# A change to a kernel

A Trainium2 kernel in Tile. Each change is traced through the code before it is run; then its result is given, and at the end why.

## The inputs

From the reference program:

~~~python
D_MODEL = 1024
BATCH = 1
SEQ = 128
DEPTH = 2
DEC_BATCH = 1
DEC_SEQ = 256
PAST_LEN = 128
GRID_W = 64
MIX_WIDTH = D_MODEL
A_WIDTH = MIX_WIDTH // 2
A_HEADS = 4
A_V_DIM = A_WIDTH // A_HEADS
A_QK_DIM = A_V_DIM // 2
B_WIDTH = MIX_WIDTH // 4
C_WIDTH = MIX_WIDTH - A_WIDTH - B_WIDTH
C_GROUPS = 4
C_GROUP_DIM = C_WIDTH // C_GROUPS
CHUNK = 128
CONV_W = 3
D_FF = 4 * D_MODEL
Q_BLOCK = 128
ROPE_BASE = 10000.0
ROPE_AXIS_DIM = A_QK_DIM // 2
IN_WIDTH = 3 * A_WIDTH + 3 * B_WIDTH + 2 * C_WIDTH
EPS = 1e-6
kernel_name = 'hybrid_diffattn_conv_chunkmlp_prefix_dit'
_drawn_inputs = setup_inputs
def setup_inputs(seed: int = 0) -> dict:
    key = jax.random.key(seed)
    ks = jax.random.split(key, 24)
    n = lambda k, s, sc: jax.random.normal(k, s, jnp.float32) * sc
    return {
        'x_prompt': n(ks[0], (BATCH, SEQ, D_MODEL), 1.0),
        'x_sample': n(ks[1], (DEC_BATCH, DEC_SEQ, D_MODEL), 1.0),
        'cache_k': n(ks[2], (DEC_BATCH, DEPTH, PAST_LEN, A_HEADS, 2 * A_QK_DIM), 1.0),
        'cache_v': n(ks[3], (DEC_BATCH, DEPTH, PAST_LEN, A_HEADS, A_V_DIM), 1.0),
        'c': n(ks[4], (DEC_BATCH, D_MODEL), 1.0),
        'c_ctx': n(ks[5], (D_MODEL,), 1.0),
        'w_mod': n(ks[6], (DEPTH, D_MODEL, 6 * D_MODEL), 0.5 * D_MODEL ** -0.5),
        'b_mod': n(ks[7], (DEPTH, 6 * D_MODEL), 0.02),
        'norm_mix': 1.0 + n(ks[8], (DEPTH, D_MODEL), 0.02),
        'norm_mlp': 1.0 + n(ks[9], (DEPTH, D_MODEL), 0.02),
        'w_in': n(ks[10], (DEPTH, D_MODEL, IN_WIDTH), D_MODEL ** -0.5),
        'lam_q1': n(ks[11], (DEPTH, A_QK_DIM), 0.1),
        'lam_k1': n(ks[12], (DEPTH, A_QK_DIM), 0.1),
        'lam_q2': n(ks[13], (DEPTH, A_QK_DIM), 0.1),
        'lam_k2': n(ks[14], (DEPTH, A_QK_DIM), 0.1),
        'subln': 1.0 + n(ks[15], (DEPTH, A_V_DIM), 0.02),
        'conv_w': n(ks[16], (DEPTH, CONV_W, B_WIDTH), CONV_W ** -0.5),
        'conv_b': n(ks[17], (DEPTH, B_WIDTH), 0.02),
        'w_s': n(ks[18], (DEPTH, C_GROUPS, CHUNK, CHUNK), CHUNK ** -0.5),
        'b_s': 1.0 + n(ks[19], (DEPTH, C_GROUPS, CHUNK), 0.02),
        'w_out': n(ks[20], (DEPTH, MIX_WIDTH, D_MODEL), MIX_WIDTH ** -0.5),
        'w_up': n(ks[21], (DEPTH, D_MODEL, D_FF), D_MODEL ** -0.5),
        'w_down': n(ks[22], (DEPTH, D_FF, D_MODEL), D_FF ** -0.5),
        'norm_final': 1.0 + n(ks[23], (D_MODEL,), 0.02),
    }
def setup_inputs(seed=0):
    import zlib
    import numpy as np
    out = dict(_drawn_inputs(seed))
    spreads = {}
    factors = {'norm_mix': 2.843,
     'norm_mlp': 4.576,
     'lam_q1': 6.32,
     'lam_k1': 6.1,
     'lam_q2': 7.442,
     'lam_k2': 8.0,
     'subln': 64.0,
     'conv_b': 24.869,
     'b_s': 25.344,
     'norm_final': 8.447,
     'cache_k': 8.0,
     'cache_v': 8.0}
    for name, (base, spread) in spreads.items():
        noise = np.random.default_rng([zlib.crc32(name.encode()), seed]).standard_normal(out[name].shape)
        drawn = base * np.exp(spread * noise) if base else spread * noise
        out[name] = __import__('jax').numpy.asarray(drawn.astype(out[name].dtype))
    for name, factor in factors.items():
        out[name] = (out[name] * factor).astype(out[name].dtype)
    return out
~~~

## The kernel

This version passes the check below.

~~~python
import heapq
import math
from contextlib import ExitStack
import concourse.bass as bass
import concourse.tile as tile
from concourse import mybir
from concourse._compat import with_exitstack
F32 = mybir.dt.float32
F32R = mybir.dt.float32r
AF = mybir.ActivationFunctionType
ALU = mybir.AluOpType
AX = mybir.AxisListType
P = 128
DM = 1024
KT = DM // P
DEPTH = 2
TP = 128
TS = 256
T = TP + TS
NH = 4
GRID_W = 64
EPS = 1e-6
FT = 4 * DM // P
HALF = FT // 2
NPRE = (3, 2)
PARTS = 4
WAIT = {
    "sums_up": (8, 7),
    "sums_down": (5, 0),
    "hid0": (1, 1),
    "hid1": (3, 3),
    "later": (4, 4),
    "later2": (4, 6),
    "spread": (2, 0),
    "final": (4, 3, 3, 3),
    "rstd": (3, 9),
    "at0": (1, 1),
    "at1": (2, 1),
    "at2": (3, 3),
    "at3": (2, 2),
    "at4": (5, 5),
    "at5": (1, 3),
    "at6": (4, 2),
    "at7": (2, 2),
    "at8": (2, 2),
    "at9": (2, 2),
    "at10": (3, 4),
    "at11": (1, 1),
    "at12": (1, 1),
    "k0": (1, 1),
    "k1": (5, 5),
    "k2": (1, 3),
    "q0": (1, 1),
    "q1": (5, 6),
    "q2": (1, 2),
    "fh0": (14, 14),
    "fh1": (2, 5),
    "fh2": (2, 2),
    "fh3": (5, 5),
    "cv0": (1, 3),
    "cv1": (2, 2),
    "cv2": (2, 3),
    "cm0": (1, 1),
    "sy": (2, 2),
    "normed": (3, 3),
    "wait_normed": (1, 12),
    "mix": (4, 4),
    "heads": (4, 1),
    "mods": (5, 0),
    "mods0": (2, 0),
    "sums": (7, 0),
    "sums0": (58, 0),
    "unit0": (24, 24),
    "head": (24, 24),
    "late": (0, 5),
    "unit": (8, 8),
}
GROUPS = ((0, 0, TP), (1, TP, T))
S_BMOD, S_NMIX, S_NMLP, S_SUBLN, S_CW, S_CB = 0, 48, 56, 64, 65, 71
S_LAYER = 73
S_FINAL = DEPTH * S_LAYER
S_ALL = S_FINAL + KT
Q0, K0, V0, GB0, GC0, XI0, U0, VS0 = 0, 512, 1024, 1536, 1792, 2048, 2304, 2560
TE = T + 2
@with_exitstack
def dit_kernel(ctx, tc, xT, cT, wmod, wmodT, wall, ck, cv, ws, lam, bs_in, small, rope, ident_in, yT, kT_out, v_out):
    nc = tc.nc
    const = ctx.enter_context(tc.tile_pool(name="const", bufs=1))
    wpool = ctx.enter_context(tc.tile_pool(name="wpool", bufs=1))
    work = ctx.enter_context(tc.tile_pool(name="work", bufs=2))
    ps = ctx.enter_context(tc.tile_pool(name="ps", bufs=1, space=bass.MemoryType.PSUM))
    ET = mybir.EngineType
    ctx.enter_context(tc.manual_schedule(engines={ET.PE, ET.Activation, ET.DVE, ET.Pool}))
    mm = nc.tensor.matmul
    ahead = wpool.tile([P, 1024], F32, tag="raw", name="raw", bufs=6)
    nc.sync.dma_start(ahead, wmod[0, 0])
    c_sb = const.tile([P, KT, 2], F32, name="c_sb")
    nc.sync.dma_start(c_sb, cT)
    ident = const.tile([P, P], F32, name="ident")
    x = const.tile([P, KT, T], F32, name="x")
    sm = const.tile([P, S_ALL], F32, name="sm")
    bs = const.tile([P, DEPTH, 2, P], F32, name="bs")
    rp = const.tile([P, 2, TS], F32, name="rp")
    ones_d = const.tile([P, P], F32, name="ones_d")
    nc.vector.memset(ones_d, 1.0 / DM)
    sel = const.tile([P, 2], F32, name="sel")
    sh = const.tile([P, KT, 32], F32, name="sh")
    nc.vector.memset(sh, 0.0)
    nc.scalar.preload_act_table_set("natural_log_exp_and_others")
    sct = const.tile([P, KT, 32], F32, name="sct")
    nc.vector.memset(sct, 0.0)
    se = const.tile([P, KT, 2], F32, name="se")
    nc.scalar.activation(se, c_sb, AF.Exp, scale=-1.0)
    nc.vector.tensor_scalar_add(se, se, 1.0)
    nc.vector.reciprocal(se, se)
    nc.vector.tensor_mul(sct[:, :, 0:2], c_sb, se)
    queue = []
    clock = [0, 0]
    def start(gen, delay=0):
        clock[1] += 1
        heapq.heappush(queue, (clock[0] + delay, clock[1], gen))
    def step():
        _, _, gen = heapq.heappop(queue)
        wait = next(gen, None)
        if wait is not None:
            start(gen, wait)
    def go(gen):
        wait = next(gen, None)
        if wait is not None:
            start(gen, wait)
    def tick(n=1):
        for _ in range(n):
            clock[0] += 1
            while queue and queue[0][0] <= clock[0]:
                step()
    def drain():
        while queue:
            clock[0] = max(clock[0], queue[0][0])
            step()
    def once(f, *args):
        f(*args)
        yield from ()
    def steps(gen, n, every):
        for i in range(n):
            next(gen, None)
            if i < n - 1:
                yield every
    ready = []
    state = {"chunk": 0}
    def raw_chunk(src):
        r = wpool.tile([P, 1024], F32, tag="raw", name="raw", bufs=6)
        nc.sync.dma_start(r, src)
        return r
    def refill(r=None):
        i = state["chunk"]
        if i == wall.shape[0]:
            return
        state["chunk"] = i + 1
        if r is None:
            r = raw_chunk(wall[i])
        hi = wpool.tile([P, 1024], F32R, tag="whi", name="whi", bufs=4)
        lo = wpool.tile([P, 1024], F32R, tag="wlo", name="wlo", bufs=4)
        ready.append((hi, lo))
        nc.scalar.copy(hi, r)
        yield 2
        nc.vector.tensor_sub(lo, r, hi.bitcast(F32))
    def chunk():
        return ready.pop(0)
    def acc_tile(name="acc"):
        return ps.tile([P, 512], F32, tag="acc", name=name, bufs=4)
    def misc_tile(name="misc"):
        return ps.tile([P, 512], F32, tag="misc", name=name, bufs=3)
    def temp(name):
        return work.tile([P, T], F32, name=name, tag="tA", bufs=4)
    def mm3(out, w, a, wsl, asl, first, last):
        (wh, wl), (ah, al) = w, a
        mm(out, wh[wsl], ah[asl], start=first, stop=False)
        mm(out, wh[wsl], al[asl], start=False, stop=False)
        mm(out, wl[wsl], ah[asl], start=False, stop=last)
    modv = [const.tile([P, 6, KT, 2], F32, name=f"modv{d}") for d in range(DEPTH)]
    amix = [const.tile([P, KT, 2], F32, name=f"amix{d}") for d in range(DEPTH)]
    amlp = [const.tile([P, KT, 2], F32, name=f"amlp{d}") for d in range(DEPTH)]
    def mod_done(d, v, base, dts=slice(0, KT)):
        def column(o):
            c = sm[:, d * S_LAYER + o + dts.start : d * S_LAYER + o + dts.stop]
            return c.unsqueeze(2).to_broadcast([P, dts.stop - dts.start, 2])
        nc.vector.tensor_add(modv[d][:, v, dts], base[:, dts], column(S_BMOD + v * KT))
        if v in (1, 4):
            nc.vector.scalar_tensor_tensor(
                (amix if v == 1 else amlp)[d][:, dts],
                modv[d][:, v, dts],
                1.0,
                column(S_NMIX if v == 1 else S_NMLP),
                ALU.add,
                ALU.mult,
            )
    def mod_products():
        for i, (d, v) in enumerate(MOD_PE):
            pm = ps.tile([P, 256], F32, tag="mod", name="pm", bufs=1)
            tr = work.tile([P, KT, 32], F32, name="tr", tag="rtmp", bufs=1)
            n = per = PARTS if i == 0 else 1
            width = 256 // n
            for f in range(n):
                own = slice(f * width, f * width + width)
                for q in range(KT // per):
                    w = ahead if (i, f, q) == (0, 0, 0) else raw_chunk(wmod[i, f * KT // per + q])
                    for k in range(per):
                        kt = q * per + k
                        for j in range(4):
                            mm(
                                pm[32 * j : 32 * j + 32, own],
                                sct[:, kt, :],
                                w[:, (4 * k + j) * width : (4 * k + j + 1) * width],
                                start=(kt == 0),
                                stop=(kt == KT - 1),
                            )
                    yield
                dts = slice(f * KT // n, (f + 1) * KT // n)
                nc.vector.transpose(tr[:, dts].rearrange("p a b -> p (a b)"), pm[:, own])
                mod_done(d, v, tr[:, :, 0:2], dts)
                yield
    hh = const.tile([P, KT, TE], F32R, name="hh")
    hl = const.tile([P, KT, TE], F32R, name="hl")
    cb = const.tile([P, 2, DM], F32, name="cb")
    rows = const.tile([P, 256], F32R, name="rows")
    pick = const.tile([P, 4, 2], F32R, name="pick")
    def spread_silu():
        part = work.tile([P, 2, KT, 32], F32, name="part", tag="e")
        hr = work.tile([P, KT, 2], F32R, name="hr", bufs=1)
        nc.gpsimd.memset(part[:, 0], 0.0)
        nc.scalar.copy(hr, sct[:, :, 0:2])
        nc.vector.tensor_copy(part[:, 0, :, 0:2], hr.bitcast(F32))
        nc.vector.tensor_sub(part[:, 0, :, 2:4], sct[:, :, 0:2], hr.bitcast(F32))
        nc.vector.transpose(*(part[:, i].rearrange("p a b -> p (a b)") for i in (1, 0)))
        nc.scalar.copy(rows, part[:, 1].rearrange("p a b -> p (a b)"))
        ident4 = ident.rearrange("p (j g) -> p j g", j=4)
        nc.vector.tensor_add(pick, ident4[:, :, 0:2], ident4[:, :, 2:4])
        nc.vector.reduce_sum(sel, ident.rearrange("p (j g) -> p g j", j=4)[:, 0:2], axis=AX.X)
        yield
        for g in range(2):
            out = cb[:, g].rearrange("p (k j c) -> p j k c", k=KT, j=4)
            for j in (0, 2):
                pb = misc_tile("pb")
                for i in range(2):
                    mm(pb[:, 256 * i : 256 * i + 256], pick[:, j + i, g : g + 1].to_broadcast([P, P]), rows, start=True, stop=True)
                nc.scalar.copy(out[:, j : j + 2], pb.rearrange("p (j k c) -> p j k c", j=2, k=KT))
                yield
    def mod_sums():
        for i, (d, v) in enumerate(MOD_DVE):
            mr = work.tile([P, KT, 2], F32, name="mr", bufs=2)
            for dt in range(KT):
                w = raw_chunk(wmodT[i, dt])
                for g in range(2):
                    junk = work.tile([P, DM], mybir.dt.bfloat16, name="junk", bufs=1)
                    nc.vector.scalar_tensor_tensor(
                        junk, w, 1.0, cb[:, g], ALU.mult, ALU.mult, accum_out=mr[:, dt, g : g + 1]
                    )
                    if (dt, g) == (KT - 1, 1):
                        mod_done(d, v, mr)
                    yield
    products = mod_products()
    sums = mod_sums()
    stat = {}
    def stat_tile(dt, eng=nc.gpsimd):
        sq = temp("sq")
        nc.scalar.activation(sq, x[:, dt, :], AF.Square)
        if dt == 0:
            stat["sq0"] = sq
        elif dt == 1:
            stat["acc"] = work.tile([P, T], F32, name="sacc", bufs=1)
            nc.vector.scalar_tensor_tensor(stat["acc"], stat["sq0"], 8.0 * EPS, sq, ALU.add, ALU.add)
        else:
            eng.tensor_add(stat["acc"], stat["acc"], sq)
    def rsqrt_refined(y, a, ms):
        nc.vector.tensor_mul(a, y, y)
        nc.vector.scalar_tensor_tensor(a, a, -0.5, ms, ALU.mult, ALU.mult)
        nc.vector.scalar_tensor_tensor(y, a, 1.5, y, ALU.add, ALU.mult)
    def rstd_of_x():
        pm = misc_tile("pstat")
        mm(pm[:, 0:T], ones_d, stat["acc"], start=True, stop=True)
        y = stat["rstd"] = work.tile([P, T], F32, name="rstd", bufs=1)
        yield 2
        nc.scalar.activation(y, pm[:, 0:T], AF.Ln)
        nc.scalar.activation(y, y, AF.Exp, scale=-0.5)
        yield 2
        a = work.tile([P, T], F32, name="rtmp", tag="rtmp", bufs=1)
        rsqrt_refined(y, a, pm[:, 0:T])
    def normed(scale, shift, every):
        def times(dt):
            t = temp("t")
            for g, a, b in GROUPS:
                nc.vector.scalar_tensor_tensor(
                    t[:, a:b], x[:, dt, a:b], scale[:, dt, g : g + 1], stat["rstd"][:, a:b], ALU.mult, ALU.mult
                )
            return t
        t = times(0)
        for dt in range(KT):
            for g, a, b in GROUPS:
                nc.scalar.activation(hh[:, dt, a:b], t[:, a:b], AF.Identity, bias=shift[:, dt, g : g + 1])
            ahead = times(dt + 1) if dt + 1 < KT else None
            for g, a, b in GROUPS:
                nc.vector.scalar_tensor_tensor(
                    hl[:, dt, a:b], t[:, a:b], shift[:, dt, g : g + 1], hh[:, dt, a:b].bitcast(F32),
                    ALU.add, ALU.subtract,
                )
            t = ahead
            if dt + 1 < KT:
                yield every
    def scaled_high(dt, scale):
        for g, a, b in GROUPS:
            nc.scalar.activation(hh[:, dt, a:b], x[:, dt, a:b], AF.Identity, scale=scale[:, dt, g : g + 1])
    def scaled_low(dt, scale):
        for g, a, b in GROUPS:
            nc.vector.scalar_tensor_tensor(
                hl[:, dt, a:b], x[:, dt, a:b], scale[:, dt, g : g + 1], hh[:, dt, a:b].bitcast(F32),
                ALU.mult, ALU.subtract,
            )
    def shift_columns(shift):
        nc.scalar.copy(hh[:, :, T:TE], shift)
        nc.vector.tensor_sub(hl[:, :, T:TE], shift, hh[:, :, T:TE].bitcast(F32))
    def residual(dt, pacc, gate):
        for g, a, b in GROUPS:
            nc.vector.scalar_tensor_tensor(
                x[:, dt, a:b], pacc[:, a:b], gate[:, dt, g : g + 1], x[:, dt, a:b], ALU.mult, ALU.add
            )
    def final_scale(dt, cols=slice(0, T)):
        xs = x[:, dt, cols]
        nc.scalar.activation(xs, xs, AF.Identity, scale=sm[:, S_FINAL + dt : S_FINAL + dt + 1])
    def finish_x(dt, pacc, gate, scale, last=False):
        residual(dt, pacc, gate)
        if scale is not None:
            yield 1
            scaled_high(dt, scale)
            yield 1
            scaled_low(dt, scale)
            stat_tile(dt)
        elif last:
            yield 1
            stat_tile(dt)
            final_scale(dt)
    def proj_tiles(a, n=1, cols=T, name="acc", order=tuple(range(KT)), later=0, make=acc_tile):
        w = [chunk() for _ in range(n)]
        pt = [make(name) for _ in range(n)]
        for i0, kt in enumerate(order):
            for i in range(n):
                mm3(pt[i][:, 0:cols], w[i], a, (slice(None), slice(kt * P, kt * P + P)),
                    (slice(None), kt, slice(0, cols)), i0 == 0, i0 == KT - 1)
                tick()
        for _ in range(n):
            start(refill(), later) if later else go(refill())
        return pt if n > 1 else pt[0]
    def proj_tokens(a, width):
        n = 512 // width
        acc = [acc_tile("nat") for _ in range(-(-3 // n))]
        out = [acc[i // n][:, i % n * width : (i % n + 1) * width] for i in range(3)]
        per = 1024 // width
        for c in range(KT // per):
            wh, wl = chunk()
            for i in range(per):
                kt = c * per + i
                cols = slice(i * width, i * width + width)
                for tt in range(T // P):
                    ah = a[0][:, kt, tt * P : tt * P + P]
                    al = a[1][:, kt, tt * P : tt * P + P]
                    o = out[tt]
                    mm(o, ah, wh[:, cols], start=(kt == 0 and tt % n == 0), stop=False)
                    mm(o, ah, wl[:, cols], start=False, stop=False)
                    mm(o, al, wh[:, cols], start=False, stop=(kt == KT - 1 and (tt % n == n - 1 or tt == 2)))
                    if width == 512 or tt < 2:
                        tick(1 if tt < 2 else 2)
            go(refill())
        return out
    def shift_products(raws, bias, t0, t1):
        n = t1 - t0
        pb = misc_tile("psh")
        for r in range(2):
            for j in range(4):
                kt = 4 * r + j
                mm(pb[32 * j : 32 * j + 32, 0 : n * P], sh[:, kt, :], raws[:, t0:t1, kt * P : kt * P + P],
                   start=(r == 0), stop=(r == 1))
        yield 2
        sb = work.tile([P, 512], F32, name="shb", tag="e")
        nc.scalar.copy(sb[:, 0 : n * P], pb[:, 0 : n * P])
        yield 2
        po = misc_tile("psb")
        for i in range(n):
            mm(po[:, 2 * i : 2 * i + 2], sb[:, i * P : i * P + P], sel, start=True, stop=True)
        yield 2
        nc.vector.tensor_copy(bias[:, t0:t1], po[:, 0 : 2 * n].rearrange("p (i g) -> p i g", g=2))
    z = const.tile([P, T + 3], F32, name="z")
    nc.gpsimd.memset(z, 0.0)
    ZSEG = ((0, TP, 1), (TP, T, 2))
    KSEG = ((0, 0, TP, 0), (1, TP, T, 2 * TP))
    neg_lam = const.tile([P, DEPTH], F32, name="neg_lam")
    subg = const.tile([P, DEPTH], F32, name="subg")
    def lambdas(d):
        li = 0.8 - 0.6 * math.exp(-0.3 * d)
        lv = work.tile([P, 4, 64], F32, name="lv", tag="e")
        nc.sync.dma_start(lv, lam[d])
        yield 2
        pr = work.tile([P, 2, 64], F32, name="lpr", bufs=1)
        nc.vector.tensor_mul(pr, lv[:, 0::2, :], lv[:, 1::2, :])
        s2 = work.tile([P, 2], F32, name="ls", bufs=1)
        nc.vector.reduce_sum(s2, pr, axis=AX.X)
        nc.scalar.activation(s2, s2, AF.Exp)
        yield 1
        nc.vector.tensor_sub(neg_lam[:, d : d + 1], s2[:, 1:2], s2[:, 0:1])
        nc.vector.tensor_scalar_add(neg_lam[:, d : d + 1], neg_lam[:, d : d + 1], -li)
        s = d * S_LAYER + S_SUBLN
        nc.vector.tensor_scalar_mul(subg[:, d : d + 1], sm[:, s : s + 1], 1.0 - li)
    for d in range(DEPTH):
        lay = d * S_LAYER
        wt = {name: waits[d] for name, waits in WAIT.items() if len(waits) == DEPTH}
        a = (hh, hl)
        bias = work.tile([P, 2 * NPRE[d], 2], F32, name=f"bias{d}", bufs=1)
        def evict(i):
            h = i // 2
            if i % 2 == 0:
                for g, s0, s1, off in KSEG:
                    nc.vector.tensor_mul(k_t[:, h, off : off + s1 - s0], pre[i][:, s0:s1], stat["rstd"][:, s0:s1])
            else:
                nc.vector.scalar_tensor_tensor(
                    q_t[:, h], pre[i][:, 0:T], 0.125, stat["rstd"], ALU.mult, ALU.mult
                )
        def mixer_tiles():
            mix = wpool.tile([P, HALF * T], F32, tag="hidL", name="mix")
            return (
                mix[:, 0:1152].rearrange("p (h t) -> p h t", h=3),
                mix[:, 1152:2688].rearrange("p (h t) -> p h t", h=3),
                mix[:, 2688:4224].rearrange("p (n c) -> p n c", n=3),
                mix[:, 4224:4736],
                mix[:, 4736:5248].rearrange("p (g t) -> p g t", g=NH),
                mix[:, 5248:6016].rearrange("p (n c) -> p n c", n=3),
            )
        if d == 0:
            raws = wpool.tile([P, 2 * NPRE[d], 1024], F32, tag="hidH", name="raws")
            w2 = [refill(raws[:, i]) for i in range(2 * NPRE[d])]
            spread = spread_silu()
            def load_raw(i):
                nc.sync.dma_start(raws[:, i], wall[i])
            def split(i):
                next(w2[i])
                next(w2[i], None)
            def scaled(dt):
                scaled_high(dt, amix[d])
                scaled_low(dt, amix[d])
            def load_x(dt):
                nc.sync.dma_start(x[:, dt], xT[:, dt])
            next(products)
            nc.sync.dma_start(sm, small)
            next(products)
            load_raw(0)
            load_x(0)
            load_x(1)
            for i in range(1, 4):
                load_raw(i)
            nc.sync.dma_start(ident, ident_in)
            next(w2[0])
            next(products)
            next(w2[0], None)
            for dt in range(2):
                scaled(dt)
            for i in range(1, 4):
                split(i)
            pre = [acc_tile("pkq") for _ in range(4)]
            w4 = [chunk() for _ in range(4)]
            def pre_step(j, kt):
                mm3(pre[j][:, 0:T], w4[j], a, (slice(None), slice(kt * P, kt * P + P)),
                    (slice(None), kt, slice(0, T)), kt == 0, kt == KT - 1)
                tick()
            for f in range(PARTS - 1):
                for s in range(8):
                    pre_step(s // 2, 2 * f + s % 2)
                    if s in ((5, 6), (0, 2), (0, 1))[f]:
                        next(products)
                for dt in (2 * f + 2, 2 * f + 3):
                    load_x(dt)
                if f == PARTS - 2:
                    for i in (4, 5):
                        load_raw(i)
                next(products)
                for dt in (2 * f + 2, 2 * f + 3):
                    scaled(dt)
                for dt in (2 * f, 2 * f + 1):
                    stat_tile(dt, eng=nc.vector)
                if f == 0:
                    next(spread)
            for dt in (KT - 2, KT - 1):
                stat_tile(dt, eng=nc.vector)
            def shifted():
                yield from steps(products, KT + 1, 2)
                nc.vector.tensor_copy(sh[:, :, 0:2], modv[0][:, 0])
                yield wt["wait_normed"]
                yield from normed(amix[d], modv[d][:, 0], wt["normed"])
            start(shifted(), 1)
            start(steps(spread, 4, 3), wt["spread"])
            start(rstd_of_x(), wt["rstd"])
            q_t, k_t, v_t, cv_t, wsT, vsn = mixer_tiles()
            for k in (4, 5):
                start(w2[k], 4 * k - 14)
            for i in range(4):
                start(once(evict, i), 10 + i)
            for j in range(4):
                for kt in (KT - 2, KT - 1):
                    pre_step(j, kt)
            for _ in range(2):
                start(refill(), wt["later2"])
            for i in (4, 5):
                pre.append(proj_tiles(a, 1, T, "pkq", later=wt["later"], make=misc_tile if i == 4 else acc_tile))
                evict(i)
        else:
            q_t, k_t, v_t, cv_t, wsT, vsn = mixer_tiles()
            start(rstd_of_x(), wt["rstd"])
            pre = proj_tiles(a, 2, TE, "pkq")
            def evict_all(i):
                nc.vector.tensor_copy(bias[:, i], pre[i][:, T:TE])
                evict(i)
            for i in range(2):
                start(once(evict_all, i), 1 + i)
            def norm_part():
                yield wt["wait_normed"]
                yield from normed(amix[d], modv[d][:, 0], wt["normed"])
            start(norm_part())
            for i in (2, 3):
                pre.append(proj_tiles(a, 1, TE, "pkq", later=wt["later"]))
                evict_all(i)
        def split_y(i, yf):
            nc.scalar.copy(y[:, 0, i], yf)
            yield wt["sy"]
            nc.vector.tensor_sub(y[:, 1, i], yf, y[:, 0, i].bitcast(F32))
        LO, HI = slice(0, 64), slice(64, 128)
        parts = {}
        def rope_apply(t):
            rt = work.tile([P, 2, TS], F32, name="rt", tag="rope", bufs=1)
            s, t1 = rt[:, 0], rt[:, 1]
            nc.vector.stream_shuffle(s, t, [(i + 16) % 32 for i in range(32)])
            nc.gpsimd.tensor_mul(t1, t, rp[:, 0])
            nc.gpsimd.tensor_mul(s, s, rp[:, 1])
            nc.gpsimd.tensor_add(t, t1, s)
        def keys(h):
            k = k_t[:, h % 3]
            nc.sync.dma_start(k[:, TP : 2 * TP], ck[d, h])
            nc.sync.dma_start(kT_out[d, h], k[:, 0:TP])
            yield wt["k0"]
            rope_apply(k[:, 2 * TP :])
            yield wt["k1"]
            kh = work.tile([P, 2, T], F32R, name="kh")
            kl = work.tile([P, T], F32R, name="kl")
            parts[h] = [kh, kl]
            for c, own in enumerate((LO, HI)):
                nc.scalar.copy(kh[own, c], k[own, TP:])
            yield wt["k2"]
            for c, (own, other) in enumerate(((LO, HI), (HI, LO))):
                nc.scalar.copy(kh[other, c], k[own, TP:])
                nc.vector.tensor_sub(kl[own], k[own, TP:], kh[own, c].bitcast(F32))
        def queries(h):
            q = q_t[:, h % 3]
            yield wt["q0"]
            rope_apply(q[:, TP:T])
            yield wt["q1"]
            qs = work.tile([P, 2, TS], F32R, name="qs")
            parts[h].append(qs)
            for c, own in enumerate((LO, HI)):
                nc.scalar.copy(qs[own, c], q[own, TP:T])
            yield wt["q2"]
            for c, (own, other) in enumerate(((LO, HI), (HI, LO))):
                nc.vector.tensor_sub(qs[other, c], q[own, TP:T], qs[own, c].bitcast(F32))
        def first_heads():
            for h in range(NPRE[d]):
                if h != 1:
                    if d == 0:
                        yield from shift_products(raws, bias, 2 * h, 2 * h + 4 - h)
                    qb = bias[:, 2 * h + 1 : 2 * h + 4 - h : 2]
                    nc.vector.tensor_scalar_mul(qb, qb, 0.125)
                if h == 2:
                    yield wt["fh0"]
                for g, s0, s1, off in KSEG:
                    kk = k_t[:, h, off : off + s1 - s0]
                    nc.scalar.activation(kk, kk, AF.Identity, bias=bias[:, 2 * h, g : g + 1])
                go(keys(h))
                yield wt["fh1"]
                for g, s0, s1, off in KSEG:
                    qq = q_t[:, h, s0:s1]
                    nc.scalar.activation(qq, qq, AF.Identity, bias=bias[:, 2 * h + 1, g : g + 1])
                yield wt["fh2"]
                go(queries(h))
                yield wt["fh3"]
        def later_heads():
            for h in range(NPRE[d], NH):
                pk = proj_tiles(a, name="pk")
                for g, s0, s1, off in KSEG:
                    nc.scalar.copy(k_t[:, h % 3, off : off + s1 - s0], pk[:, s0:s1])
                go(keys(h))
                pq = proj_tiles(a, name="pq")
                nc.scalar.mul(q_t[:, h % 3], pq[:, 0:T], 0.125)
                go(queries(h))
        at_tiles = {}
        def attention(h, u):
            nk = TP if u == 0 else T
            kh, kl, qs = parts[h]
            sc = [misc_tile("sc") for c in range(2)]
            for c in range(2):
                r = slice(64 * c, 64 * c + 64)
                if u == 0:
                    mm(sc[c][:, 0:TP], q_t[r, h % 3, 0:TP], k_t[r, h % 3, 0:TP], start=True, stop=True)
                else:
                    cols = slice((u - 1) * P, u * P)
                    mm(sc[c][:, 0:T], qs[:, c, cols], kh[:, c], start=True, stop=False)
                    mm(sc[c][:, 0:T], qs[r, c, cols], kl[r], start=False, stop=True)
            yield wt["at0"]
            nm = work.tile([P, 2], F32, name="nm")
            for c in range(2):
                nc.vector.tensor_reduce(nm[:, c : c + 1], sc[c][:, 0:nk], AX.X, ALU.max, negate=True)
            yield wt["at1"]
            e = work.tile([P, 2, T], F32, name="e", tag="e")
            s = work.tile([P, 2], F32, name="s")
            for c in range(2):
                nc.scalar.activation(
                    e[:, c, 0:nk], sc[c][:, 0:nk], AF.Exp, bias=nm[:, c : c + 1], accum_out=s[:, c : c + 1]
                )
            yield wt["at2"]
            nc.vector.reciprocal(s, s)
            nc.vector.tensor_scalar_mul(s[:, 1:2], s[:, 1:2], neg_lam[:, d : d + 1])
            nc.scalar.mul(e[:, 1, 0:nk], e[:, 1, 0:nk], s[:, 1:2])
            yield wt["at3"]
            nc.vector.scalar_tensor_tensor(e[:, 0, 0:nk], e[:, 0, 0:nk], s[:, 0:1], e[:, 1, 0:nk], ALU.mult, ALU.add)
            yield wt["at4"]
            pt = misc_tile("pt")
            for j in range(nk // P):
                nc.tensor.transpose(pt[:, j * P : j * P + P], e[:, 0, j * P : j * P + P], ident)
            yield wt["at5"]
            if u == 0:
                at_tiles[h] = (
                    work.tile([P, P], F32, name="atp"),
                    work.tile([P, 3, TS], F32, name="ats"),
                )
            atp, ats = at_tiles[h]
            if u == 0:
                nc.scalar.copy(atp, pt[:, 0:P])
            else:
                nc.scalar.copy(ats[:, :, (u - 1) * P : u * P], pt[:, 0:T].rearrange("p (j q) -> p j q", j=3))
            if u < 2:
                return
            yield wt["at6"]
            cols = slice(h * P, h * P + P)
            po = acc_tile("po")
            tiles = [(0, ((atp, v_t[:, 0, cols]),))]
            for i in range(2):
                vals = (cv_t[:, cols], v_t[:, 1, cols], v_t[:, 2, cols])
                tiles.append((i + 1, tuple((ats[:, j, i * P : i * P + P], vv) for j, vv in enumerate(vals))))
            for i, pairs in tiles:
                for j, (at, vv) in enumerate(pairs):
                    mm(po[:, i * P : i * P + P], at, vv, start=(j == 0), stop=(j == len(pairs) - 1))
            yield wt["at7"]
            o = work.tile([P, 3, P], F32, name="o", bufs=1)
            ms = work.tile([P, 3], F32, name="ms", bufs=1)
            for i in range(3):
                nc.scalar.activation(o[:, i], po[:, i * P : i * P + P], AF.Square, accum_out=ms[:, i : i + 1])
            yield wt["at8"]
            nc.vector.tensor_scalar(ms, ms, 1.0 / P, EPS, ALU.mult, ALU.add)
            r = work.tile([P, 3], F32, name="r", bufs=1)
            nc.scalar.activation(r, ms, AF.Ln)
            nc.scalar.activation(r, r, AF.Exp, scale=-0.5)
            yield wt["at9"]
            ra = work.tile([P, 3], F32, name="ra", bufs=1)
            rsqrt_refined(r, ra, ms)
            nc.vector.tensor_mul(
                o, po[:, 0:T].rearrange("p (i c) -> p i c", i=3), r.unsqueeze(2).to_broadcast([P, 3, P])
            )
            yield wt["at10"]
            pt = acc_tile("pot")
            for i in range(3):
                nc.tensor.transpose(pt[:, i * P : i * P + P], o[:, i], ident)
            yield wt["at11"]
            g = subg[:, d : d + 1]
            nc.scalar.activation(y[:, 0, h], pt[:, 0:T], AF.Identity, scale=g)
            yield wt["at12"]
            nc.vector.scalar_tensor_tensor(
                y[:, 1, h], pt[:, 0:T], g, y[:, 0, h].bitcast(F32), ALU.mult, ALU.subtract
            )
        def conv_input(ct, gc, px, cz):
            for s0, s1, off in ZSEG:
                nc.vector.tensor_mul(z[:, s0 + off : s1 + off], px[:, s0:s1], gc[:, s0:s1])
            yield wt["cv0"]
            w = lambda i: sm[:, lay + S_CW + 2 * i + ct : lay + S_CW + 2 * i + ct + 1]
            b = sm[:, lay + S_CB + ct : lay + S_CB + ct + 1]
            nc.scalar.activation(cz, z[:, 0 : T + 1], AF.Identity, bias=b, scale=w(0))
            yield wt["cv1"]
            for i in (1, 2):
                nc.vector.scalar_tensor_tensor(cz, z[:, i : T + 1 + i], w(i), cz, ALU.mult, ALU.add)
        def conv_output(ct, pb, cz):
            yf = temp("yf")
            for s0, s1, off in ZSEG:
                nc.vector.tensor_mul(yf[:, s0:s1], pb[:, s0:s1], cz[:, s0 + off - 1 : s1 + off - 1])
            yield wt["cv2"]
            yield from split_y(NH + ct, yf)
        def conv(ct):
            pg = proj_tiles(a, name="pgc")
            gc = work.tile([P, T], F32, name="gc", tag="tB", bufs=2)
            nc.scalar.copy(gc, pg[:, 0:T])
            px = proj_tiles(a, name="pxi")
            cz = work.tile([P, T + 1], F32, name="cz", tag="tB", bufs=2)
            go(conv_input(ct, gc, px, cz))
            pb = proj_tiles(a, name="pgb")
            go(conv_output(ct, pb, cz))
        def chunk_mix(ct, mx):
            pm = misc_tile("pmix")
            for g2 in range(2):
                g = 2 * ct + g2
                for i in range(3):
                    mm(pm[64 * g2 : 64 * g2 + 64, i * P : i * P + P], vsn[:, i, 64 * g : 64 * g + 64], wsT[:, g, :],
                       start=True, stop=True)
            yield wt["cm0"]
            nc.vector.tensor_add(
                mx, pm[:, 0:T].rearrange("p (a b) -> p a b", a=3),
                bs[:, d, ct].unsqueeze(1).to_broadcast([P, 3, P]),
            )
        def chunk_mlp(ct):
            mx = work.tile([P, 3, P], F32, name="mx", tag="tB", bufs=2)
            start(chunk_mix(ct, mx), wt["mix"])
            pu = proj_tiles(a, name="pu")
            yf = temp("yf")
            nc.vector.tensor_mul(yf, pu[:, 0:T], mx.rearrange("p a b -> p (a b)"))
            start(split_y(NH + 2 + ct, yf), 1)
        if d == 0:
            nc.sync.dma_start(rp, rope)
        nc.sync.dma_start(cv_t, cv[d])
        nc.sync.dma_start(wsT, ws[d])
        start(first_heads(), wt["heads"])
        if d == 0:
            nc.sync.dma_start(bs, bs_in)
            for i in range(DEPTH):
                start(lambdas(i), 4 + 4 * i)
            start(steps(products, 3 * KT + 3, wt["mods"]), wt["mods0"])
            start(steps(sums, 2 * KT, wt["sums"]), wt["sums0"])
        def units(h):
            for u in range(3):
                go(attention(h, u))
                yield wt["unit"]
        for h in range(NH):
            start(units(h), wt["unit0"] + wt["head"] * h + (wt["late"] if h > 1 else 0))
        nat = proj_tokens(a, 512)
        for i, pt in enumerate(nat):
            nc.scalar.copy(v_t[:, i, :], pt)
        nc.sync.dma_start(v_out[d], v_t[:, 0, :])
        y = wpool.tile([P, 2, KT, T], F32R, tag="hidH", name="y")
        if d == 0:
            conv(0)
        later_heads()
        for ct in range(1 - d, 2):
            conv(ct)
        nat = proj_tokens(a, 256)
        for i, pt in enumerate(nat):
            nc.scalar.copy(vsn[:, i, :], pt)
        for ct in range(2):
            chunk_mlp(ct)
        shift_columns(modv[d][:, 3])
        ya = (y[:, 0], y[:, 1])
        for i0 in range(0, KT, 2):
            outs = proj_tiles(ya, 2, T, "po2", (4, 5, 6, 0, 1, 2, 7, 3))
            for i in range(2):
                go(finish_x(i0 + i, outs[i], modv[d][:, 2], amlp[d]))
        if d == 1:
            start(steps(sums, 2 * KT, wt["sums_up"]), 2)
        for f in range(2):
            if d == 0:
                start(steps(sums, 16, wt["sums_up"]), 2)
            ah = wpool.tile([P, HALF, T], F32R, tag="hidH", name="ah")
            al = wpool.tile([P, HALF, T], F32R, tag="hidL", name="al")
            def hidden(i, pt, wait=0):
                if wait:
                    yield wait
                r = temp("relu")
                ub = work.tile([P, 2], F32, name="ub")
                nc.vector.tensor_copy(ub, pt[:, T:TE])
                nc.vector.tensor_mul(r, pt[:, 0:T], stat["rstd"])
                yield wt["hid0"]
                for g, s0, s1 in GROUPS:
                    nc.scalar.activation(r[:, s0:s1], r[:, s0:s1], AF.Relu, bias=ub[:, g : g + 1])
                nc.scalar.activation(r, r, AF.Square)
                nc.scalar.copy(ah[:, i], r)
                yield wt["hid1"]
                nc.vector.tensor_sub(al[:, i], r, ah[:, i].bitcast(F32))
            if f == 0:
                pts = proj_tiles(a, 2, TE, "pup")
                go(rstd_of_x())
                for i, pt in enumerate(pts):
                    go(hidden(i, pt, 5 + 2 * i))
            for i in range(2 - 2 * f, HALF):
                go(hidden(i, proj_tiles(a, 1, TE, "pup")))
            last = f == 1 and d + 1 == DEPTH
            if f == 1 and not last:
                shift_columns(modv[d + 1][:, 0])
            if d == 0:
                start(steps(sums, 24, wt["sums_down"]), 2)
            def down(pt, w, c, cols):
                for k in range(8):
                    kt = c * 8 + k
                    mm3(pt[:, cols], w, (ah, al), (slice(None), slice(k * P, k * P + P)),
                        (slice(None), kt, cols), kt == 0, kt == HALF - 1)
                    tick()
            for dt in range(KT - 1 if last else KT):
                pt = acc_tile("pdn")
                for c in range(2):
                    down(pt, chunk(), c, slice(0, T))
                    go(refill())
                go(finish_x(dt, pt, modv[d][:, 5], amix[d + 1] if f == 1 and not last else None, last))
    gate = modv[DEPTH - 1][:, 5]
    y = work.tile([P, T], F32, name="rstd", bufs=1)
    newton = work.tile([P, T], F32, name="rtmp", tag="rtmp", bufs=1)
    def finish_part(dt, group, pt):
        g, a, b = group
        cols = slice(a, b)
        nc.vector.scalar_tensor_tensor(
            x[:, dt, cols], pt[:, cols], gate[:, dt, g : g + 1], x[:, dt, cols], ALU.mult, ALU.add
        )
        yield 1
        sq = temp("sq")
        nc.scalar.activation(sq[:, cols], x[:, dt, cols], AF.Square)
        yield wf[0]
        pm = misc_tile("pstat")
        mm(pm[:, cols], ones_d, stat["acc"][:, cols], start=True, stop=False)
        mm(pm[:, cols], ones_d, sq[:, cols], start=False, stop=True)
        yield wf[1]
        nc.scalar.activation(y[:, cols], pm[:, cols], AF.Ln)
        nc.scalar.activation(y[:, cols], y[:, cols], AF.Exp, scale=-0.5)
        final_scale(dt, cols)
        yield wf[2]
        rsqrt_refined(y[:, cols], newton[:, cols], pm[:, cols])
        for k in range(0, KT, 2):
            eng = nc.gpsimd if k == 4 else nc.vector
            xs = x[:, k : k + 2, cols]
            eng.tensor_mul(xs, xs, y[:, cols].unsqueeze(1).to_broadcast([P, 2, b - a]))
            nc.sync.dma_start(yT[k : k + 2, :, cols].rearrange("k p t -> p k t"), xs)
            yield wf[3]
    w = [chunk() for _ in range(2)]
    wf = WAIT["final"]
    for group in reversed(GROUPS):
        pt = acc_tile("pdn")
        for c in range(2):
            down(pt, w[c], c, slice(*group[1:]))
        go(finish_part(KT - 1, group, pt))
    drain()
MOD_PE = ((0, 1), (0, 0), (0, 2), (0, 3), (0, 4))
MOD_DVE = ((0, 5), (1, 1), (1, 0), (1, 2), (1, 3), (1, 4), (1, 5))
_OUTS = [((KT, P, T), "float32"), ((DEPTH, NH, P, TP), "float32"), ((DEPTH, TP, 512), "float32")]
def _tiles(w, cols):
    import numpy as np
    return np.ascontiguousarray(w[:, cols : cols + P].reshape(KT, P, P).transpose(1, 0, 2)).reshape(P, 1024)
def _pack(inp):
    import numpy as np
    A = {k: np.asarray(v) for k, v in inp.items()}
    xt = np.concatenate([A["x_prompt"][0], A["x_sample"][0]], 0).T
    out = {"xT": xt.reshape(KT, P, T).transpose(1, 0, 2)}
    out["cT"] = np.stack([A["c_ctx"], A["c"][0]], 1).reshape(KT, P, 2).transpose(1, 0, 2)
    wm = A["w_mod"].reshape(DEPTH, KT, P, 6, KT, 4, 32)
    mods = [wm[d, :, :, v].transpose(0, 1, 3, 2, 4).reshape(KT, P, 1024) for d, v in MOD_PE]
    d, v = MOD_PE[0]
    first = wm[d, :, :, v].reshape(KT // PARTS, PARTS, P, PARTS, KT // PARTS, 4, 32).transpose(3, 0, 2, 1, 5, 4, 6)
    mods[0] = first.reshape(KT, P, 1024)
    out["wmod"] = np.stack(mods)
    wm = A["w_mod"].reshape(DEPTH, DM, 6, KT, P)
    out["wmodT"] = np.stack([wm[d, :, v].transpose(1, 2, 0) for d, v in MOD_DVE])
    chunks = []
    for d in range(DEPTH):
        w = A["w_in"][d]
        kq = [_tiles(w, base + h * P) for h in range(NH) for base in (K0, Q0)]
        wv = w[:, V0 : V0 + 512].reshape(4, 2, P, 512).transpose(0, 2, 1, 3)
        convs = [[_tiles(w, base + ct * P) for base in (GC0, XI0, GB0)] for ct in range(2)]
        n = 2 * NPRE[d]
        chunks += kq[:n] + list(wv.reshape(4, P, 1024))
        if d == 0:
            chunks += convs[0] + kq[n:] + convs[1]
        else:
            chunks += kq[n:] + convs[0] + convs[1]
        wv = w[:, VS0 : VS0 + 256].reshape(2, 4, P, 256).transpose(0, 2, 1, 3)
        chunks += list(wv.reshape(2, P, 1024))
        for ct in range(2):
            chunks.append(_tiles(w, U0 + ct * P))
        for i in range(KT):
            chunks.append(_tiles(A["w_out"][d], i * P))
        for f in range(2):
            for i in range(HALF):
                chunks.append(_tiles(A["w_up"][d], (f * HALF + i) * P))
            for dt in range(KT):
                for c in range(2):
                    r0 = f * 2048 + c * 1024
                    chunks.append(_tiles(A["w_down"][d][r0 : r0 + 1024], dt * P))
    out["wall"] = np.stack(chunks)
    out["ck"] = A["cache_k"][0].transpose(0, 2, 3, 1)
    out["cv"] = A["cache_v"][0].reshape(DEPTH, P, 512)
    out["ws"] = A["w_s"].transpose(0, 3, 1, 2)
    small = np.zeros((P, S_ALL), np.float32)
    lam = np.stack([A[n] for n in ("lam_q1", "lam_k1", "lam_q2", "lam_k2")], 1)
    out["lam"] = np.broadcast_to(lam[:, None], (DEPTH, P, 4, 64))
    out["bs"] = np.repeat(A["b_s"].reshape(DEPTH, 2, 2, P), 64, 2).transpose(2, 0, 1, 3)
    col = lambda v: v.reshape(-1, P).T
    for d in range(DEPTH):
        o = d * S_LAYER
        small[:, o + S_BMOD : o + S_BMOD + 48] = col(A["b_mod"][d])
        small[:, o + S_NMIX : o + S_NMIX + 8] = col(A["norm_mix"][d])
        small[:, o + S_NMLP : o + S_NMLP + 8] = col(A["norm_mlp"][d])
        small[:, o + S_SUBLN] = A["subln"][d]
        small[:, o + S_CW : o + S_CW + 6] = col(A["conv_w"][d])
        small[:, o + S_CB : o + S_CB + 2] = col(A["conv_b"][d])
    small[:, S_FINAL:] = col(A["norm_final"])
    out["small"] = small
    inv = (10000.0 ** (-np.arange(0, 32, 2, dtype=np.float32) / np.float32(32))).astype(np.float32)
    tok = np.arange(TS)
    ang = np.stack([(tok // GRID_W).astype(np.float32)[None] * inv[:, None],
                    (tok % GRID_W).astype(np.float32)[None] * inv[:, None]])
    cos, sin = np.cos(ang), np.sin(ang)
    cs = np.stack([cos, cos], 1).reshape(64, TS)
    sn = np.stack([-sin, sin], 1).reshape(64, TS)
    out["rope"] = np.stack([np.tile(cs, (2, 1)), np.tile(sn, (2, 1))], 1).astype(np.float32)
    out["ident"] = np.eye(P, dtype=np.float32)
    return {k: np.ascontiguousarray(v) for k, v in out.items()}
def kernel(**inputs):
    import numpy as np
    import concourse.bacc as bacc
    from concourse.bass_utils import run_bass_kernel_spmd
    packed = _pack(inputs)
    nc = bacc.Bacc("TRN2", target_bir_lowering=False, num_devices=1)
    arrays, args = {}, []
    for name, a in packed.items():
        arrays[f"in_{name}_dram"] = a
        args.append(nc.dram_tensor(f"in_{name}_dram", a.shape, mybir.dt.from_np(a.dtype), kind="ExternalInput").ap())
    for i, (shape, dtype) in enumerate(_OUTS):
        args.append(nc.dram_tensor(f"out_{i}_dram", shape, mybir.dt.from_np(np.dtype(dtype)), kind="ExternalOutput").ap())
    with tile.TileContext(nc) as tc:
        dit_kernel(tc, *args)
    r = run_bass_kernel_spmd(nc, [arrays], core_ids=[0]).results[0]
    y = r["out_0_dram"].reshape(DM, T).T
    y_prompt = np.ascontiguousarray(y[:TP])[None]
    y_sample = np.ascontiguousarray(y[TP:])[None]
    new_k = np.ascontiguousarray(r["out_1_dram"].transpose(0, 3, 1, 2))[None]
    new_v = r["out_2_dram"].reshape(1, DEPTH, TP, NH, P)
    return y_prompt, y_sample, new_k, new_v
~~~

## The check

Each version is built for the chip and then run in the instruction-level simulator with its race detector on. The run must end, and the outputs must be finite and agree with the reference within bounds. A version can fail by a data race, a semaphore race, a deadlock, NaN or inf, wrong values, a read of memory that it has not written, or a refusal by the build. The simulator fills memory that was never written with NaN and refuses most reads of bytes that still belong to an earlier tile. Tile gives a tile its slot at its first write; tiles of one tag take their slots in the order in which the code first writes them, while other ready work may be reordered; a deadlock over slots is found when the kernel is built. The race detector takes semaphore waits and drains, with what follows from them, as order. Queue order serves between TensorE's matmuls and transposes, except in the row-tile case below; on another engine it does not order a compute instruction's write after an earlier compute instruction's read, whatever the distance. It also counts as data races, when nothing orders them, two engines on one PSUM bank and 32-partition quadrant, reads included; two matmuls from different row tiles of one tiling mode into one bank and quadrant; and two Pool instructions in which different Q7 cores both read or both write the same 16 partitions, the cores being counted from each operand's start partition. A wait on an engine's compute instruction covers its earlier compute instructions. Most reads of SBUF or PSUM bytes last written under another tensor's name are refused, padding included.

## Change 1, to the kernel above

~~~diff
--- before.py
+++ after.py
@@ -22,7 +22,7 @@
 EPS = 1e-6
 FT = 4 * DM // P
 HALF = FT // 2
-NPRE = (3, 2)
+NPRE = (3, 3)
 PARTS = 4
 WAIT = {
     "sums_up": (8, 7),
@@ -521,7 +521,7 @@
                 yield wt["wait_normed"]
                 yield from normed(amix[d], modv[d][:, 0], wt["normed"])
             start(norm_part())
-            for i in (2, 3):
+            for i in range(2, 2 * NPRE[d]):
                 pre.append(proj_tiles(a, 1, TE, "pkq", later=wt["later"]))
                 evict_all(i)
         def split_y(i, yf):
~~~

### Trace

1. Hunk 1 sets `NPRE = (3, 3)`. It touches `bias1` (now [P, 6, 2]), the loops of `first_heads` and `later_heads`, and `n` in `_pack`, all for d=1. Hunk 2 makes the single `pkq` loop run i=2..5, so two more acc tiles (tag "acc", 4 bufs) are made and `evict_all` writes heads 0..2 of `k_t` and `q_t`.

2. Does weight order still match? For d=1 `_pack` emits `kq[:6]`, wv, `kq[6:]`, convs. The kernel pops 2+4 chunks, four for v, two for h=3, then conv(0) and conv(1). It matches.

3. Are bias slices legal? `2 * h + 1 : 2 * h + 4 - h : 2` gives 1,3 for h=0 and 5 for h=2. All lie within 6 columns, and each is written by `evict_all`. The tile grows by 16 bytes per partition.

4. Does `ready` run dry? It holds 4 entries; each extra projection pops one, and the earlier delayed refill lands 4 ticks into the next. It stays at 2 or more.

5. Which `hh` do the added projections read? Let the first pair end at tick 16. `start(norm_part())` first runs at 17 and yields 12, so `normed` writes dt=0 at 29, dt=1 at 32, dt=7 at 50. Tile i=3 reads kt=k around 24+k, ahead of each overwrite: kt=0 at 24, kt=7 at 31 against 50. Tile i=4 runs over 32..40: kt=0 was overwritten at 29, and kt=1 (read at 33) at 32. `evict` then multiplies by `rstd` again and `first_heads` adds bias again. Heads 2's k and q mix normalized and merely scaled rows, so the values would be wrong if the program ran.

6. Next, the slot timetable. Let S=0 be where `start(first_heads(), wt["heads"])` runs for d=1. Head 0: `keys` at 1, kh at 7. Head 1: `keys` at 13, kh at 19. At 25 h=2 starts and waits fh0=14, so `keys(2)` is at 39 and its kh write at 45.

7. `proj_tokens(a, 512)` takes 8 kt × 4 = 32 ticks. `later_heads` now has only h=3: pk spans 32..40, `go(keys(3))` at 40, rope at 41, and the kh first write `nc.scalar.copy(kh[own, c], k[own, TP:])` at 46.

8. `kh` comes from `work` with 2 bufs. kh(2) needs head 0's slot; head 0's units run at 24, 32, 40, so its last read precedes 45. That one closes. kh(3) needs head 1's slot. Units of head 1 start at 24+24=48, with u=1 at 56 and u=2 at 64; both read `kh[:, c]`. The ScalarE write at 46 therefore waits for TensorE matmuls emitted at 64.

9. Could TensorE reach 64 without later ScalarE work? Follow head 0, u=2: scores 40, max 41, exp 42, `nc.scalar.mul(e[:, 1...` at 45, DVE combine 47, transposes 52, `nc.scalar.copy(ats...` at 55, po matmuls 57. The copy at 55 stands behind kh(3) on ScalarE. The po matmuls at 57 read `ats` and stand ahead of the scores at 64 on TensorE. `tc.manual_schedule` lists both engines, so these stand in code order. The cycle is: kh(3) → scores(1,2) → po(0) → ats copy → kh(3).

10. Does the same arithmetic condemn the old count? With NPRE 2, pk for h=3 ended at 56 and kh(3) was written at 62, against the read at 64. Ticks 62..64 on TensorE hold projection matmuls on chunks already split, and sc(1,2) takes misc slots freed by the exps at 58. Head 0's ats copy at 55 precedes 62. No cycle; the 16 ticks lost from `later_heads` create it.

11. Remaining place: `k_t[:, 0]` is overwritten by head 3 at 40, after head 0's u=0 scores at 24 and its kh/kl copies at 7 and 10. `q_t[:, 0]` is overwritten at 48, after the same scores at 24 and the `qs` reads at 17. Both are safe in code order.

12. Weighing: step 5 gives wrong numbers only if the program runs. Step 9 is a slot cycle in fixed orders, met when the kernel is built, and so earlier. The forecast is a deadlock over the second `kh` slot in layer 1; wrong values are the fallback should the order be looser than the code suggests.

Verdict before the run: it deadlocks (chance of passing: 3 in 100).

### Result

The version deadlocked.

~~~text
DeadlockException: Deadlock detected!
Tile kh_5489 (needed by I-5491, InstTensorCopy from kernel.py::551) is waiting for a slot of tag 'kh' (without tag= or offset=, a tile's tag is its name) of pool 'work' (bufs=2); all of that tag's slots are held by kh_5295, kh_5479.
Tile raw_5912 (needed by I-5913, InstDMACopy from kernel.py::152) is waiting for a slot of tag 'raw' (without tag= or offset=, a tile's tag is its name) of pool 'wpool' (bufs=6); all of that tag's slots are held by raw_5514, raw_5585, raw_5664, raw_5723, raw_5775, raw_5847.
Tile pt_5550 (needed by I-5551, InstMatmult from kernel.py::630) is waiting for a slot of tag 'misc' of pool 'ps' (bufs=3); all of that tag's slots are held by pt_5472, sc_5506, sc_5507.
If the tiles on a line above must be live at the same time, raise bufs= for their tag or give some of them another tag.
  line 930, in kernel: with tile.TileContext(nc) as tc:
~~~

## Trying a fix

Steps 8 and 9 found it: kh_5489 is head 3's tile in layer 1, and kh_5295 or kh_5479 is head 1's, read until tick 64. Layer 0 supplies the missing 24 ticks by running `conv(0)` before `later_heads`; layer 1 needs that order and its timing, including step 5's normalization.

~~~diff
--- before.py
+++ after.py
@@ -64,5 +64,5 @@
     "sy": (2, 2),
     "normed": (3, 3),
-    "wait_normed": (1, 12),
+    "wait_normed": (1, 28),
     "mix": (4, 4),
     "heads": (4, 1),
@@ -73,5 +73,5 @@
     "unit0": (24, 24),
     "head": (24, 24),
-    "late": (0, 5),
+    "late": (0, 0),
     "unit": (8, 8),
 }
@@ -745,9 +745,7 @@
         nc.sync.dma_start(v_out[d], v_t[:, 0, :])
         y = wpool.tile([P, 2, KT, T], F32R, tag="hidH", name="y")
-        if d == 0:
-            conv(0)
+        conv(0)
         later_heads()
-        for ct in range(1 - d, 2):
-            conv(ct)
+        conv(1)
         nat = proj_tokens(a, 256)
         for i, pt in enumerate(nat):
@@ -870,8 +868,5 @@
         n = 2 * NPRE[d]
         chunks += kq[:n] + list(wv.reshape(4, P, 1024))
-        if d == 0:
-            chunks += convs[0] + kq[n:] + convs[1]
-        else:
-            chunks += kq[n:] + convs[0] + convs[1]
+        chunks += convs[0] + kq[n:] + convs[1]
         wv = w[:, VS0 : VS0 + 256].reshape(2, 4, P, 256).transpose(0, 2, 1, 3)
         chunks += list(wv.reshape(2, P, 1024))
~~~

Head 3's `kh` write moves from 46 to 70, past the scores at 64. `normed` starts at 45 and overwrites each `hh` row after its last `pkq` read. The output projection now reads `y` row 3 at 142; a late of 5 would finish that row at 146, zero gives 141. The packed weights follow the new order. The risk is that one-tick margin, or an uncounted misc or acc slot; both recount as free. Chance of passing: 84 in 100.

The patched version passed the check.

The run confirms that the build no longer deadlocks and that the values agree; the patched version was not run on a chip. The patch cures the fault. It keeps three early heads but gives up starting head 3 straight after the v projection, and layer 1's normalization starts later. `wait_normed`, `late` and the reordering were not tested apart. A third `kh` buffer alone, untried, would by the code not be enough: `kl` also has two buffers. Its first write for head 3, on VectorE at 49, needs the slot that head 1's scores read until 64, and the maxima at 57, which those scores need for their misc slots, stand behind that write.

## Why change 1 failed

The rule is that under `tc.manual_schedule` each listed engine keeps code order, while a slot is kept until its last reader; the code and the message show it. A write may stand before that reader only if nothing which the reader needs stands behind the write on its own engine. With two early heads, head 3's `kh` write at 62 met this: head 0's last `ats` copy, at 55, was already ahead of it.

On a chip. The build stops while the instructions are being ordered, so no program exists and nothing reaches a chip.

The trace in hindsight. The forecast was right. Steps 7 to 9 decided it. The message shows the cycle closing earlier than step 9's po matmuls at 57: TensorE already stops at head 0's transposes at 52, for want of a misc slot. Two are held for exps at 50 and one for an `ats` copy at 47, all behind head 3's `kh` write at 46. Step 10's recount for two early heads (62 against 64) holds. Step 5's second fault is real by the code but was never run alone; the patched version lacks it, since `wait_normed` = 28 puts the first overwrite of `hh` at 45, after the last projection reads kt=0 at 40, and kt=1 falls at 48 against 41. Step 9's reliance on code order under `tc.manual_schedule` is borne out by the message.

To carry over. When a change moves a tile's first write, or the last reader of the slot it reuses, in a manually ordered kernel, recount the two ticks against each other. Where the write comes first, check whether that reader needs anything that stands behind the write on its own engine. Do this for every tag written alongside.
